# A change to a kernel

A Trainium2 kernel in raw Bass. Each change is traced through the code before it is run; then its result is given, and at the end why.

## The inputs

From the reference program:

~~~python
D_MODEL = 1024
BATCH = 1
SEQ = 512
DEPTH = 2
MIX_WIDTH = D_MODEL
MLA_HEADS = 8
MLA_NOPE_DIM = 64
MLA_ROPE_DIM = 32
MLA_V_DIM = 64
MLA_Q_LORA = 384
MLA_KV_LORA = 256
MLA_WIDTH = MLA_HEADS * MLA_V_DIM
ROPE_THETA = 10000.0
Q_BLOCK = 128
CONV_CH = MIX_WIDTH - MLA_WIDTH
CONV_GROUPS = 8
CONV_K = 31
IN_COLS = MLA_Q_LORA + MLA_KV_LORA + MLA_ROPE_DIM + 2 * CONV_CH
D_FF = 2816
FFN_CONV_K = 3
EPS = 1e-6
N_MIXERS = 2
N_SSD_LAYERS = (DEPTH + 1) // 2
N_HGRN_LAYERS = DEPTH // 2
SSD_EXPAND = 2
SSD_D_INNER = SSD_EXPAND * D_MODEL
SSD_HEAD_DIM = 64
SSD_N_HEADS = SSD_D_INNER // SSD_HEAD_DIM
SSD_N_GROUPS = 4
SSD_HEADS_PER_GROUP = SSD_N_HEADS // SSD_N_GROUPS
SSD_D_STATE = 128
SSD_CONV_WIDTH = 4
SSD_CHUNK = 128
SSD_BC_DIM = SSD_N_GROUPS * SSD_D_STATE
SSD_CONV_DIM = SSD_D_INNER + 2 * SSD_BC_DIM
SSD_IN_DIM = SSD_D_INNER + SSD_CONV_DIM + SSD_N_HEADS
HGRN_EXPAND = 128
HGRN_N_HEADS = D_MODEL // HGRN_EXPAND
HGRN_HEAD_V = D_MODEL // HGRN_N_HEADS
def setup_inputs(seed=0):
    out = dict(first_inputs(seed))
    for name, value in second_inputs(seed + 1).items():
        if name != "x":
            out[name + "_2"] = value
    return out
def setup_inputs(seed=0):
    import zlib
    import numpy as np
    out = dict(_drawn_inputs(seed))
    spreads = {}
    factors = {'g_mix': 8.0,
     'g_q': 8.0,
     'g_kv': 8.0,
     'b_dw_conv': 4.575,
     'g_conv_ln': 8.0,
     'b_conv_ln': 8.0,
     'g_ffn': 4.776,
     'b_dw_ffn': 4.981,
     'g_final': 2.945,
     'ssd_conv_b_2': 6.57,
     'ssd_d_2': 8.0,
     'ssd_norm_w_2': 8.0,
     'hgrn_norm_w_2': 8.0}
    for name, (base, spread) in spreads.items():
        noise = np.random.default_rng([zlib.crc32(name.encode()), seed]).standard_normal(out[name].shape)
        drawn = base * np.exp(spread * noise) if base else spread * noise
        out[name] = __import__('jax').numpy.asarray(drawn.astype(out[name].dtype))
    for name, factor in factors.items():
        out[name] = (out[name] * factor).astype(out[name].dtype)
    return out
~~~

## The kernel

This version passes the check below. Parts that the changes do not touch are left out, as marked.

~~~python
import math
from contextlib import ExitStack
import numpy as np
import concourse.bass as bass
from concourse import mybir
F32 = mybir.dt.float32
F32R = mybir.dt.float32r
I32 = mybir.dt.int32
U8 = mybir.dt.uint8
ALU = mybir.AluOpType
ACT = mybir.ActivationFunctionType
AX = mybir.AxisListType.X
P = 128
S = 512
TT = S // P
D = 1024
KD = D // P
# ... lines 18 to 30 left out
BLK = 8 * P
R = 4
# ... lines 33 to 52 left out
HF = F2 // 2
# ... lines 54 to 95 left out
B_DT = 0
B_G = 1
B_SO = B_G + GROUPS * GB
B_PQ = [B_SO + 2 * KD, 0]
B_ML = [B_PQ[0] + 1, 0]
B_PG = [B_ML[0] + 2 * F2, 0]
B_H = B_PG[0] + 9
B_HO = B_H + 4 * HH
B_PQ[1] = B_HO + KD
B_ML[1] = B_PQ[1] + 1
B_PG[1] = B_ML[1] + 2 * F2
NBLK = NB1 + B_PG[1] + 9
A_IN = 0
A_K = A_IN + W_IN
A_Q = A_K + HEADS // 2
A_WO = A_Q + HEADS
A_UP = A_WO + KD
A_DN = A_UP + 2 * FT
A_ALL = A_DN + KD
X_DT = DEPTH * A_ALL
X_G = X_DT + 1
X_SO = X_G + GROUPS * GB
X_ML = [X_SO + KD, 0]
X_PG = [X_ML[0] + 2 * (HF + KD), 0]
X_H = X_PG[0] + KD
X_HO = X_H + 4 * HH
X_ML[1] = X_HO + KD
X_PG[1] = X_ML[1] + 2 * (HF + KD)
CONV_T = ["B", "C", "x0", "x1", "x2", "x3"]
TILES = [(0, "dt")] + [(0, c) for c in CONV_T]
for _g in range(GROUPS):
    TILES += [(_g, f"z{_t}") for _t in range(GT)]
    if _g + 1 < GROUPS:
        TILES += [(_g + 1, c) for c in CONV_T]
TILE_AT = {k: n for n, k in enumerate(TILES)}
MISC = []
for _g in range(GROUPS):
    MISC += [("bt", _g, 0), ("cb", _g, 0)] + [("xt", _g, c) for c in range(TT)] + [("st", _g, 0)]
    MISC += [("st", _g, 1), ("st", _g, 2)]
    if _g:
# ... lines 136 to 141 stand in the diff
    es = ExitStack()
    with es:
        def sem(name):
            return es.enter_context(nc.semaphore(name))
        top = [16512]
        def at(name, shape, dt=F32, off=None):
            size = int(np.prod(shape[1:])) * mybir.dt.size(dt)
            if off is None:
                off = top[0]
                top[0] += (size + 31) // 32 * 32
            return nc.alloc_sbuf_tensor_at(name, shape, dt, offset=off), off
        w_raw, _ = at("w_raw", [P, R, BLK])
        w_hi, _ = at("w_hi", [P, R, BLK], F32R)
        w_lo, _ = at("w_lo", [P, R, BLK], F32R)
        xres, _ = at("xres", [P, KD, S])
        x_hi, o_xhi = at("x_hi", [P, KD, S], F32R)
        x_lo, o_xlo = at("x_lo", [P, KD, S], F32R)
        ident, _ = at("ident", [P, P])
        ones, _ = at("ones", [P, P])
        rope_cs, o_rope = at("rope_cs", [P, S])
        rstd, _ = at("rstd", [P, S])
        root, o_root = at("root", [P, S])
        ssum, o_ssum = at("ssum", [P, S])
        sq, o_sq = at("sq", [P, 2, S])
        ones_r, o_onr = at("ones_r", [P, P], F32R)
        prm, _ = at("prm", [P, NPRM, 1])
        negmax, _ = at("negmax", [P, 2, TT])
        rowinv, _ = at("rowinv", [P, TT])
        consts, _ = at("consts", [P, 8])
        epsc, turn, eps2 = consts[:, 0:1], consts[:, 1:2], consts[:, 2:3]
        spare = {ACT.Sqrt: consts[:, 4:5], ACT.Silu: consts[:, 5:6], ACT.Exp: consts[:, 6:7]}
        half_mean, _ = at("half_mean", [P, P], F32, o_rope)
        row, _ = at("row", [P, 6, TT], F32, o_rope + 512)
        lbt, o_lbt = at("lbt", [P, 3, HH])
        rowm, _ = at("rowm", [P, 2, TT], F32, o_lbt)
        ecol, _ = at("ecol", [P, 3], F32, o_lbt + 32)
        ebias, _ = at("ebias", [P, 2, 1], F32, o_lbt + 64)
        top[0] = (top[0] + 127) // 128 * 128
        big = top[0]
        v_sb, _ = at("v_sb", [P, TT, HEADS, VW], F32, o_xhi)
# ... lines 182 to 251 left out
        y_parts = ([(y2_hi[:, k, :], y0_lo[:, k, :] if k < 3 else y3_lo[:, 0, :]) for k in range(4)]
                   + [(x_hi[:, k, :], x_lo[:, k, :]) for k in (4, 5, 6, 7, 0, 1, 2, 3)]
# ... lines 254 to 264 left out
        pp_kept = [pp_rest[:, 0, :], pp_rest[:, 1, :], pp_rest[:, 2, :], pf[:, 0, :]]
# ... lines 266 to 269 left out
        o_hi, o_lo = x_hi, x_lo
# ... lines 271 to 288 left out
        ps = [es.enter_context(nc.psum_tensor(f"ps{i}", [P, S], F32)) for i in range(8)]
# ... lines 290 to 296 left out
        acc_ready = sem("acc_ready")
# ... lines 298 to 325 left out
        s_out, out_ready = sem("s_out"), sem("out_ready")
# ... lines 327 to 332 left out
                                                            sem("h_ready"))
        csb_done, csb_read, dec_ready, m_ready = sem("csb_done"), sem("csb_read"), sem("dec_ready"), sem("m_ready")
        yh_done, y_read, yz_ready = sem("yh_done"), sem("y_read"), sem("yz_ready")
        gsum_ready, root2_ready, y_norm, y_hi_ready, y_split = (sem("gsum_ready"), sem("root2_ready"), sem("y_norm"),
                                                               sem("y_hi_ready"), sem("y_split"))
        t_new, mean_done, xc_ready, lsq_ready, lsq_used = (sem("t_new"), sem("mean_done"), sem("xc_ready"), sem("lsq_ready"),
                                                           sem("lsq_used"))
        lnu_ready, ln_ready2, x2_split = sem("lnu_ready"), sem("ln_ready2"), sem("x2_split")
        relu_ready, ahi_ready, a_split = sem("relu_ready"), sem("ahi_ready"), sem("a_split")
        p_round, p_split, pp_done, psg_ready, ple_x, ple_hi = (sem("p_round"), sem("p_split"), sem("pp_done"), sem("psg_ready"),
                                                               sem("ple_x"), sem("ple_hi"))
        pp_moved = sem("pp_moved")
        sk_ready, q0_ready, qk_ready, fch_ready = sem("sk_ready"), sem("q0_ready"), sem("qk_ready"), sem("fch_ready")
        q2_ready, vT_ready, sg2_ready, vt_done, vt_ready = (sem("q2_ready"), sem("vT_ready"), sem("sg2_ready"),
                                                            sem("vt_done"), sem("vt_ready"))
        hd_done, lv_done, pred_done, lv6_ready = sem("hd_done"), sem("lv_done"), sem("pred_done"), sem("lv6_ready")
        off_done, off_ready = sem("off_done"), sem("off_ready")
        inv_ready = sem("inv_ready")
        o2_done, osq_ready, ov_ready, ost_done, o2_ready, ohi_ready, o2_split = (
            sem("o2_done"), sem("osq_ready"), sem("ov_ready"), sem("ost_done"), sem("o2_ready"), sem("ohi_ready"),
            sem("o2_split"))
        block = es.enter_context(nc.Block())
        @block.sync
        def _(sp):
            x_in = xT.rearrange("(t p) s -> p t s", p=P)
            sp.dma_start(wtmp[64:128, :].bitcast(I32), pos_d.to_broadcast([64, S])).then_inc(s_prm, 16)
            sp.dma_start(prm[:, 0:PL, 0], prm_d[:, 0:PL]).then_inc(s_prm, 16)
            sp.dma_start(w_raw[:, 0, :], wts[0]).then_inc(w_loaded[0], 16)
            sp.dma_start(xres[:, 0:4, :], x_in[:, 0:4, :]).then_inc(s_x, 16)
            sp.dma_start(w_raw[:, 1, :], wts[1]).then_inc(w_loaded[1], 16)
            sp.dma_start(xres[:, 4:8, :], x_in[:, 4:8, :]).then_inc(s_p, 16)
            sp.dma_start(prm[:, PL:, 0], prm_d[:, PL:]).then_inc(s_id, 16)
            sp.dma_start(ident[:, :], ident_d).then_inc(s_id, 16)
            for s in range(2, R):
                sp.dma_start(w_raw[:, s, :], wts[s]).then_inc(w_loaded[s], 16)
            with sp.Fori(1, NBLK // R) as i:
                for s in range(R):
                    sp.wait_ge(w_split[s], i)
                    sp.dma_start(w_raw[:, s, :], wts[i * R + s]).then_inc(w_loaded[s], 16)
            for s in range(NBLK % R):
# ... lines 373 to 382 stand in the diff
                s, i = n % R, n // R
                pool.wait_ge(w_loaded[s], i * 16 + 16)
                if i:
                    pool.wait_ge(w_used[s], i + s // (R - 1))
                a, b = slice(0, BLK // 2), slice(BLK // 2, BLK)
                nc.gpsimd.tensor_scalar(w_hi[:, s, a], w_raw[:, s, a], 1.0, 0.0, ALU.mult, ALU.add).then_inc(w_rounded[s], 1)
                nc.gpsimd.tensor_scalar(w_hi[:, s, b], w_raw[:, s, b], 1.0, 0.0, ALU.mult, ALU.add).then_inc(w_rounded[s], 1)
                pool.wait_ge(w_rounded[s], 2 * i + 1)
                nc.gpsimd.tensor_tensor(w_lo[:, s, a], w_raw[:, s, a], w_hi[:, s, a].bitcast(F32), ALU.subtract)
                pool.wait_ge(w_rounded[s], 2 * i + 2)
                nc.gpsimd.tensor_tensor(w_lo[:, s, b], w_raw[:, s, b], w_hi[:, s, b].bitcast(F32), ALU.subtract)
                pool.drain().then_inc(w_split[s], 1)
            def conv_steps(l):
                y1 = yconv[:, POOL_CH, :]
                for a in range(N_ADDS):
                    pool.wait_ge(tap_made, l * CONV_K + a + 2)
                    if a:
                        pool.wait_ge(ptap, l * N_ADDS + a)
                    nc.gpsimd.tensor_tensor(y1, y1, ptmp[:, a % 3, :], ALU.add).then_inc(ptap, 1)
                    yield
            for l in range(DEPTH):
                steps = conv_steps(l)
                for n in range(LBLK):
                    if l == 0 and n == 2:
                        pool.wait_ge(x_split, KD)
                    if n == O_UP + 2:
                        pool.wait_ge(x_split, l * 3 * KD + 2 * KD)
                    split(l * LBLK + n)
                    for _ in range(POOL_TAPS.get(n, 0)):
                        next(steps)
            for n in range(DEPTH * LBLK, NBLK):
                if n == DEPTH * LBLK + B_DT + 4:
                    pool.wait_ge(x_split, DEPTH * 3 * KD + 2 * KD)
                split(n)
        @block.tensor
        def _(pe):
            def block_in(n):
                s = n[1] % R
                pe.wait_ge(w_split[s], n[0] + (n[1] // R + 1))
                return s
            passed = [R - 1]
            def three(out, whi, wlo, xhi, xlo, first, last):
                mm = nc.tensor.matmul(out, whi, xhi, start=first, stop=False)
                if passed:
                    mm.then_inc(w_used[passed.pop(0)], 1)
                mm = nc.tensor.matmul(out, whi, xlo, start=False, stop=False)
                if passed:
                    mm.then_inc(w_used[passed.pop(0)], 1)
                return nc.tensor.matmul(out, wlo, xhi, start=False, stop=last)
# ... lines 432 to 449 left out
            def mixer_stat(l, k):
                pe.wait_ge(sum_ready, l * 6 + (k + 1))
                for tt in range(TT):
                    c = slice(tt * P, (tt + 1) * P)
# ... lines 454 to 471 left out
            with pe.Fori(0, DEPTH) as l:
                lb = l * (LBLK // R)
                entered = {}
                for t, kt in IN_STEPS:
# ... lines 476 to 485 left out
                    mm = three(ps[b][:, :], w_hi[:, s, kt * P:(kt + 1) * P], w_lo[:, s, kt * P:(kt + 1) * P],
                               x_hi[:, kt, :], x_lo[:, kt, :], kt == 0, kt == KD - 1)
# ... lines 488 to 495 left out
                    mm.then_inc(acc_ready, 1)
# ... lines 497 to 506 left out
                for i, b in enumerate(K_BANK):
                    if b < 4:
                        bank(b, l * BU[b] + 1)
                    for kt, s in ((0, s0), (1, s1)):
                        mm = three(ps[b][:, :], w_hi[:, s, i * P:(i + 1) * P], w_lo[:, s, i * P:(i + 1) * P],
                                   kv_hi[:, kt, :], kv_lo[:, kt, :], kt == 0, kt == KKV - 1)
                    mm.then_inc(acc_ready, 1)
                def query(h):
                    bank(0, l * BU[0] + 1)
                    s = block_in((lb, O_UQ + h // 2))
                    for kt in range(KQ):
                        c = (h % 2) * Q_LORA + kt * P
                        mm = three(ps[0][:, :], w_hi[:, s, c:c + P], w_lo[:, s, c:c + P],
                                   cq_hi[:, kt, :], cq_lo[:, kt, :], kt == 0, kt == KQ - 1)
                    mm.then_inc(acc_ready, 1)
                    if h % 2:
                        passed.append(s)
                def values(tt):
# ... lines 525 to 528 left out
                    for kt, s in ((0, s0), (1, s1)):
                        c = slice(tt * P, (tt + 1) * P)
                        mm = three(ps[4 - tt % 2][:, :], kv_hi[:, kt, c], kv_lo[:, kt, c], w_hi[:, s, S:], w_lo[:, s, S:],
# ... lines 532 to 549 left out
                def scores(h, kt):
# ... lines 551 to 561 left out
                    c = slice(kt * P, (kt + 1) * P)
                    out = ps[4 - kt % 2][:, :]
                    three(out, k_hi[:, h, c], k_lo[:, h, c], q_hi[:, h % 2, :], q_lo[:, h % 2, :], True, False)
# ... lines 565 to 615 left out
                def mixed(n, ms, kts):
                    half, m0 = W_O_ORDER[n]
                    for m in ms:
# ... lines 619 to 621 left out
                        for kt in kts:
# ... lines 623 to 628 left out
                            mm = three(ps[b][:, :], w_hi[:, wo[n], c:c + P], w_lo[:, wo[n], c:c + P], yh, yl,
                                       half == 0 and kt == 0, half == 1 and kt == 3)
                        if half:
                            mm.then_inc(acc_ready, 1)
# ... lines 633 to 663 left out
                for j in range(4):
                    bank(j, l * BU[j] + 1)
                    s = block_in((lb, O_UP + j))
                    for kt in range(KD):
# ... lines 668 to 673 left out
                        mm = three(ps[j][:, :], w_hi[:, s, kt * P:(kt + 1) * P], w_lo[:, s, kt * P:(kt + 1) * P],
                                   raw_hi[kt], raw_lo[kt], kt == 0, kt == KD - 1)
                    mm.then_inc(acc_ready, 1)
                    passed.append(s)
                with pe.Fori(1, FT // 2) as i:
                    for j in range(4):
                        pe.wait_ge(acc_free[j], l * BU[j] + i + uses[j])
                        s = block_in((lb + i, O_UP + j))
                        for kt in range(KD):
                            if j == 0:
                                pe.wait_ge(x_split, l * 3 * KD + (2 * KD + kt + 1))
                            mm = three(ps[j][:, :], w_hi[:, s, kt * P:(kt + 1) * P], w_lo[:, s, kt * P:(kt + 1) * P],
                                       x_hi[:, kt, :], x_lo[:, kt, :], kt == 0, kt == KD - 1)
                        mm.then_inc(acc_ready, 1)
# ... lines 688 to 690 left out
                for m in range(KD):
                    b = m % 4
                    bank(b, l * BU[b] + 1)
                    for kt in range(FT):
# ... lines 695 to 699 left out
                        mm = three(ps[b][:, :], w_hi[:, s, c:c + P], w_lo[:, s, c:c + P],
# ... lines 701 to 703 left out
                    mm.then_inc(acc_ready, 1)
# ... lines 705 to 710 left out
            def product(b, more, base, n, parts, first=True, last=True, ready=None, middle=None):
# ... lines 712 to 714 left out
                for kt, (ph, pl) in enumerate(parts):
# ... lines 716 to 719 left out
                    mm = three(ps[b][:, :], w_hi[:, s, kt * P:(kt + 1) * P], w_lo[:, s, kt * P:(kt + 1) * P], ph, pl,
                               first and kt == 0, last and kt == len(parts) - 1)
                if last:
                    mm.then_inc(acc_ready, 1)
                passed.append(s)
            x_parts = [(x_hi[:, kt, :], x_lo[:, kt, :]) for kt in range(KD)]
# ... lines 726 to 750 left out
            def tile_steps(names):
                for name in names:
# ... lines 753 to 755 left out
                    for kt in range(KD):
                        if n == 3:
                            pe.wait_ge(x_split, DEPTH * 3 * KD + KD + kt + 1)
                        mm = three(ps[n % 3][:, :], w_hi[:, s, kt * P:(kt + 1) * P], w_lo[:, s, kt * P:(kt + 1) * P],
                                   x_hi[:, kt, :], x_lo[:, kt, :], kt == 0, kt == KD - 1)
                        if kt == KD - 1:
                            mm.then_inc(acc_ready, 1)
# ... lines 763 to 773 left out
            def head_pair(g, p):
# ... lines 775 to 781 left out
                both = [(r, slice((r % 2) * HD, (r % 2 + 1) * HD)) for r in (2 * p, 2 * p + 1)]
                for tt in range(TT):
                    c = slice(tt * P, (tt + 1) * P)
# ... lines 785 to 795 left out
            def out_steps():
                for m in range(3):
                    bank2(m)
                    s = block_in((Q0, B_SO + m))
                    for kt in range(8):
                        if m == 0:
                            pe.wait_ge(y_split, kt + 1)
                        three(ps[m][:, :], w_hi[:, s, kt * P:(kt + 1) * P], w_lo[:, s, kt * P:(kt + 1) * P], *y_parts[kt],
# ... lines 804 to 815 left out
            for kt in range(KD):
# ... lines 817 to 821 left out
                for j, s in enumerate(first):
                    mm = three(ps[j][:, :], w_hi[:, s, kt * P:(kt + 1) * P], w_lo[:, s, kt * P:(kt + 1) * P],
                               x_hi[:, kt, :], x_lo[:, kt, :], kt == 0, kt == KD - 1)
                    if kt == KD - 1:
                        mm.then_inc(acc_ready, 1)
# ... lines 827 to 899 left out
            for k in (8, 12):
                for m in range(4):
                    if k == 8:
                        slots.append(block_in((Q0, B_SO + 4 + m)))
                    for kt in range(k, k + 4):
# ... lines 905 to 907 left out
                        mm = three(ps[m][:, :], w_hi[:, slots[m], c:c + P], w_lo[:, slots[m], c:c + P], *y_parts[kt],
                                   False, kt == 15)
                    if k == 12:
                        mm.then_inc(acc_ready, 1)
                        passed.append(slots[m])
            for n, (half, m) in list(enumerate(SO_ORDER))[8:]:
                product(m % 4, 0, Q0, B_SO + n, y_parts[8 * half:8 * half + 8], half == 0, half == 1,
                        None, 0 if m == 4 and not half else None)
            def p_products(L):
                pe.wait_ge(p_split, L * KP + KP)
                s = block_in((Q0, B_PQ[L]))
                for b in range(4):
                    bank2(b)
                    for kt in range(KP):
                        c = (b * KP + kt) * P
                        mm = three(ps[b][:, :], w_hi[:, s, c:c + P], w_lo[:, s, c:c + P], p_hi[:, kt, :], p_lo[:, kt, :],
# ... lines 924 to 937 left out
            def together(banks, base, n, waited, k):
# ... lines 939 to 941 left out
                for kt in range(KD):
                    pe.wait_ge(ln_ready2, 2 * k * KD + kt + 1)
                    for b, s in zip(banks, slots):
                        mm = nc.tensor.matmul(ps[b][:, :], w_hi[:, s, kt * P:(kt + 1) * P], x_hi[:, kt, :], start=kt == 0, stop=False)
                        if passed:
                            mm.then_inc(w_used[passed.pop(0)], 1)
                        mm = nc.tensor.matmul(ps[b][:, :], w_lo[:, s, kt * P:(kt + 1) * P], x_hi[:, kt, :], start=False, stop=False)
                        if passed:
                            mm.then_inc(w_used[passed.pop(0)], 1)
                    pe.wait_ge(x2_split, waited + kt + 1)
                    for b, s in zip(banks, slots):
                        mm = nc.tensor.matmul(ps[b][:, :], w_hi[:, s, kt * P:(kt + 1) * P], x_lo[:, kt, :], start=False,
                                              stop=kt == KD - 1)
                        if kt == KD - 1:
                            mm.then_inc(acc_ready, 1)
                            passed.append(s)
            def mlp(L):
                for hf in range(2):
                    before = list(ub)
                    n0 = B_ML[L] + hf * 2 * HF
                    if hf == 0:
                        for b in range(3):
                            bank2(b)
                        together(range(3), Q0, n0, L * 3 * KD, 2 * L)
                        product(3, 0, Q0, n0 + 3, x_parts)
                        for b in range(4):
                            ub[b] = before[b]
                    with pe.Fori(1 - hf, HF // 4) as q:
                        for j in range(4):
                            product(j, q, Q0 + q, n0 + j, x_parts)
                    for b in range(4):
                        ub[b] = before[b] + HF // 4
                    for m in range(KD):
                        for h2 in range(2):
                            product(m % 4, 0, Q0, n0 + HF + 2 * m + h2, a_parts[8 * h2:8 * h2 + 8], h2 == 0, h2 == 1,
                                    (a_split, 2 + (2 * L + hf) * HF + 8 * h2) if m == 0 else None,
                                    2 * L + 1 if hf and m == 4 and h2 == 0 else None)
                row_sums(2 * L + 1)
            GX, GP = [0, 1, 3, 4], [6, 7, 2, 6]
            def gate(L):
                def side(mm4, s):
                    for kt in range(KP):
                        c = (mm4 * KP + kt) * P
                        mm = three(ps[GP[mm4]][:, :], w_hi[:, s, c:c + P], w_lo[:, s, c:c + P], p_hi[:, kt, :], p_lo[:, kt, :],
                                   kt == 0, kt == KP - 1)
# ... lines 987 to 996 stand in the diff
                side(0, s)
                row_factors(2 * L + 1)
                for mm4 in (1, 2):
                    bank2(mm4)
                    side(mm4, s)
                pe.wait_ge(p_round, (L + 1) * (KP + 1))
                side(3, s)
                passed.append(s)
                bank2(3)
                together(GX[:3], Q0, B_PG[L] + 1, L * 3 * KD + KD, 2 * L + 1)
                gated(3)
                for m in range(4, KD):
                    bank2(m % 4)
                    gated(m)
            mlp(0)
            gate(0)
            def projecting(h):
                for j in range(4):
                    bank2(j)
                    s = block_in((Q0, B_H + 4 * h + j))
                    for kt in range(KD):
                        if h == 0 and j == 0:
                            pe.wait_ge(x2_split, 2 * KD + kt + 1)
                        mm = three(ps[j][:, :], w_hi[:, s, kt * P:(kt + 1) * P], w_lo[:, s, kt * P:(kt + 1) * P],
                                   xg_hi[:, kt, :], xg_lo[:, kt, :], kt == 0, kt == KD - 1)
                        if kt == KD - 1:
                            mm.then_inc(acc_ready, 1)
                            passed.append(s)
                        yield
            def projecting_out():
                slots = []
                for kt in range(HH):
                    pe.wait_ge(o2_split, kt + 1)
                    for j in range(3):
                        if kt == 0:
                            bank2(j)
                            slots.append(block_in((Q0, B_HO + j)))
                        s = slots[j]
                        mm = three(ps[j][:, :], w_hi[:, s, kt * P:(kt + 1) * P], w_lo[:, s, kt * P:(kt + 1) * P],
                                   o_hi[:, kt, :], o_lo[:, kt, :], kt == 0, kt == HH - 1)
                        if kt == HH - 1:
                            mm.then_inc(acc_ready, 1)
# ... lines 1039 to 1045 left out
            def recurrence(h, ahead):
# ... lines 1047 to 1052 left out
                for c in range(0, S, P):
                    for r in (0, P // 2):
                        n = slice(c + r, c + r + P // 2)
                        mm = nc.tensor.matmul(ps[6][r:r + P // 2, n], K[:, n], qT[:, n], start=True, stop=True)
                mm.then_inc(hd_done, 1)
                for v in range(DIAG):
# ... lines 1059 to 1066 left out
                    for c in range(0, S, P):
                        for r in (0, P // 2):
                            n = slice(c + r, c + r + P // 2)
# ... lines 1070 to 1103 left out
                for lt in range(TT):
                    c = slice(lt * P, (lt + 1) * P)
# ... lines 1106 to 1131 left out
        def _(act):
            def rounded(m, gain):
                nc.scalar.activation(x_hi[:, m, :], xres[:, m, :], ACT.Identity, bias=0.0, scale=gain).then_inc(x_round, 1)
# ... lines 1135 to 1145 left out
            for m in range(2):
                nc.scalar.activation(sq[:, m, :], xres[:, m, :], ACT.Square).then_inc(x_sq, 1)
# ... lines 1148 to 1153 left out
            for m in range(2, KD):
                square(m, m, xres[:, m, :])
            act.wait_ge(s_id, 32)
            with act.Fori(0, DEPTH) as l:
# ... lines 1158 to 1164 left out
                def taken(t, dst, gain, i, n):
                    act.wait_ge(acc_ready, l * A_ALL + (A_IN + t + 1))
# ... lines 1167 to 1172 left out
                def sigmoid(c):
                    act.wait_ge(gate_ready, l * CT + (c + 1))
                    nc.scalar.activation(sg_sb[:, :], g_sb[:, :], ACT.Sigmoid).then_inc(sig_ready, 1)
# ... lines 1176 to 1205 left out
                for h in range(HEADS):
                    r0 = (h % 2) * 64
                    act.wait_ge(acc_ready, l * A_ALL + (A_K + h // 2 + 1))
# ... lines 1209 to 1279 left out
                for m in range(KD):
                    act.wait_ge(x_new, l * 2 * KD + (m + 1))
                    nc.scalar.activation(raw_hi[m], xres[:, m, :], ACT.Identity, bias=0.0,
                                         scale=prm[:, pc + (L_GF + m), :]).then_inc(x_round, 1)
                    square(m, lq + (KKV + KQ + CT + m), xres[:, m, :])
                sqrt(ps[4], 4, D, epsc[:, :])
                table(ACT.Silu)
                def up_in(i):
                    for z in range(2):
                        if i < 2:
                            act.wait_ge(raw_scaled, l * 4 + (2 * i + z + 1))
                        else:
                            act.wait_ge(acc_ready, l * A_ALL + (A_UP + 2 * i + z + 1))
# ... lines 1293 to 1298 left out
                for m in range(KD):
                    act.wait_ge(xn_ready, l * KD + (m + 1))
                    nc.scalar.activation(x_hi[:, m, :], xn[:, m % 2, :], ACT.Copy).then_inc(x_round, 1)
# ... lines 1302 to 1314 left out
                for m in range(KD):
                    act.wait_ge(x_new, l * 2 * KD + (KD + m + 1))
                    rounded(m, prm[:, l * KD + (GN + KD + m), :])
                    square(m, lq + (KKV + KQ + CT + KD + m), xres[:, m, :])
# ... lines 1319 to 1323 left out
            for m in range(KD):
# ... lines 1325 to 1327 left out
                else:
                    act.wait_ge(acc_ready, X_DT + 3)
                AC.activation(x_hi[:, m, :], xres[:, m, :], ACT.Copy).then_inc(x_round, 1)
# ... lines 1331 to 1334 left out
            def tile_in(name):
# ... lines 1336 to 1338 left out
                else:
                    act.wait_ge(acc_ready, X_DT + n + 1)
# ... lines 1341 to 1459 left out
            def layer_norm(k):
                for m in range(KD):
# ... lines 1462 to 1464 left out
                    AC.activation(sq[:, m % 2, :], xres[:, m, :], ACT.Square).then_inc(lsq_ready, 1)
                def keep(b):
                    act.wait_ge(pp_done, k // 2 * KD + b + 1)
                    act.wait_ge(p_split, k // 2 * KP + KP)
                    AC.activation(pp_kept[b], ps[b][:, :], ACT.Copy).then_inc(pp_moved, 1)
                    act.drain().then_inc(acc_free[b], 1)
                if k % 2 == 0:
                    keep(0)
                act.wait_ge(lnu_ready, k * (KD + 1) + 1)
                AC.activation(ps[4][:, TT:2 * TT], row[:, 2, :], ACT.Sqrt, bias=eps2[:, :]).then_inc(root2_ready, 1)
                if k % 2:
                    act.wait_ge(pp_done, k // 2 * KD + 5)
                    AC.activation(rl[:, 0, :], ps[6][:, :], ACT.Copy).then_inc(p_round, 1)
                else:
                    keep(1)
                    keep(2)
                for m in range(KD):
                    act.wait_ge(lnu_ready, k * (KD + 1) + m + 2)
                    b = prm[:, C_LB + k * KD + m, :]
                    AC.activation(x_hi[:, m, :], xres[:, m, :], ACT.Identity, bias=b).then_inc(ln_ready2, 1)
                    if m == 1 and k % 2 == 0:
                        keep(3)
                for m in range(KD):
                    act.wait_ge(x2_split, (k + k // 2) * KD + m + 1)
                    AC.activation(xres[:, m, :], xres[:, m, :], ACT.Identity,
                                  bias=prm[:, C_LB + k * KD + m, :]).then_inc(ln_ready2, 1)
            def mlp(L):
                for hf in range(2):
                    with act.Fori(0, HF // 4) as q:
                        for j in range(4):
                            n = (2 * L + hf) * HF + j
                            act.wait_ge(acc_ready, q * 4 + (X_ML[L] + hf * (HF + KD) + j + 1))
                            act.wait_ge(a_split, q * 4 + (n + 1))
                            AC.activation(rl[:, j % 2, :], ps[j][:, :], ACT.Relu).then_inc(relu_ready, 1)
                            act.wait_ge(relu_ready, q * 4 + (n + 1))
                            AC.activation(a_hi[:, q * 4 + j, :], rl[:, j % 2, :], ACT.Square).then_inc(ahi_ready, 1)
            def gated_round(m):
                act.wait_ge(ple_x, m + 1)
                AC.activation(xg_hi[:, m, :], ps[GX[m % 4]][:, :], ACT.Copy).then_inc(ple_hi, 1)
            def gated_back(m):
                act.wait_ge(x2_split, 2 * KD + m + 1)
# ... lines 1506 to 1513 stand in the diff
                    AC.activation(sgp[:, m % 2, :] if 0 < m < 4 else ps[GX[m % 4]][:, :], ps[GX[m % 4]][:, :],
                                  ACT.Sigmoid).then_inc(psg_ready, 1)
                    if L == 0 and m:
                        gated_round(m - 1)
                    if L == 0 and m >= 2:
                        gated_back(m - 2)
                if L == 0:
# ... lines 1521 to 1526 stand in the diff
            gate(0)
            AC.dma_start(lev[:, :, :], lev_d).then_inc(s_id, 16)
            p_load(1)
            act.wait_ge(small_dve, 9)
            AC.activation(lbt[:, 0, :], lbt[:, 0, :], ACT.Exp).then_inc(small_act, 1)
            p_rounded(1)
            def forget(h):
                act.wait_ge(acc_ready, X_H + 4 * h + 1)
                if h:
                    act.wait_ge(fch_ready, h)
                AC.activation(sk[:, :], ps[0][:, :], ACT.Sigmoid, scale=-1.0).then_inc(sk_ready, 1)
            def query(h):
                act.wait_ge(acc_ready, X_H + 4 * h + 2)
                if h:
                    act.wait_ge(hd_done, h)
                AC.activation(qT[:, :], ps[1][:, :], ACT.Copy).then_inc(q2_ready, 1)
            def out_round(h):
                act.wait_ge(o2_ready, h + 1)
                AC.activation(o_hi[:, h, :], ov[:, :], ACT.Copy).then_inc(ohi_ready, 1)
            def recurrence(h):
                act.wait_ge(acc_ready, X_H + 4 * h + 3)
                if h:
                    act.wait_ge(vt_done, h)
                AC.activation(vT[:, :], ps[2][:, :], ACT.Copy).then_inc(vT_ready, 1)
                act.drain().then_inc(acc_free[2], 1)
                act.wait_ge(acc_ready, X_H + 4 * h + 4)
                AC.activation(sgh[:, h % 2, :], ps[3][:, :], ACT.Silu).then_inc(sg2_ready, 1)
                act.drain().then_inc(acc_free[3], 1)
                act.wait_ge(vt_done, h + 1)
                AC.activation(vt[:, :, :], ps[7][:, :].rearrange("p (t v) -> p t v", t=TT), ACT.Copy).then_inc(vt_ready, 1)
                if h:
                    out_round(h - 1)
                if h + 1 < HH:
                    forget(h + 1)
                    query(h + 1)
                act.wait_ge(lv_done, 8 * h + 7)
                act.wait_ge(pred_done, h * DIAG + DIAG)
                AC.activation(dg[0:P // 2, :, P // 2:], ps[4][0:P // 2, :].rearrange("p (t q) -> p t q", t=TT)[:, :, P // 2:],
                              ACT.Copy).then_inc(lv6_ready, 1)
                act.wait_ge(off_done, h * 2 + 2)
# ... lines 1567 to 1590 left out
        def _(dve):
            V = nc.vector
            def split_x(m, n, gain):
                dve.wait_ge(x_round, n + 1)
                V.scalar_tensor_tensor(x_lo[:, m, :], xres[:, m, :], gain, x_hi[:, m, :].bitcast(F32), ALU.mult,
# ... lines 1596 to 1628 left out
            r = slice(64, 128)
# ... lines 1630 to 1668 left out
            with dve.Fori(0, DEPTH) as l:
# ... lines 1670 to 1672 left out
                def acc(i):
                    dve.wait_ge(acc_ready, la + (i + 1))
# ... lines 1675 to 1888 left out
                def residual(m, b, index, n, gain, sqn, sums, total=ssum):
                    acc(index)
                    ins = V.tensor_tensor(xres[:, m, :], ps[b][:, :], xres[:, m, :], ALU.add)
# ... lines 1892 to 1896 left out
                def mixed_in(m):
                    b = W_O_BANK[m]
                    acc(A_WO + m)
                    V.tensor_tensor(xres[:, m, :], ps[b][:, :], xres[:, m, :], ALU.add).then_inc(x_new, 1)
# ... lines 1901 to 1903 left out
                for m in range(KD):
# ... lines 1905 to 1907 left out
                    V.scalar_tensor_tensor(raw_lo[m], xres[:, m, :], prm[:, pc + (L_GF + m), :], raw_hi[m].bitcast(F32),
# ... lines 1909 to 1912 left out
                def normal(m):
                    if m >= 2:
                        dve.wait_ge(x_split, l * 3 * KD + (2 * KD + m - 1))
                    V.scalar_tensor_tensor(xn[:, m % 2, :], xres[:, m, :], prm[:, pc + (L_GF + m), :], ps[4][:, :],
                                           ALU.mult, ALU.mult).then_inc(xn_ready, 1)
                def normal_split(m):
                    dve.wait_ge(x_round, l * 3 * KD + (2 * KD + m + 1))
                    V.tensor_tensor(x_lo[:, m, :], xn[:, m % 2, :], x_hi[:, m, :].bitcast(F32), ALU.subtract).then_inc(x_split, 1)
# ... lines 1921 to 1983 left out
            def normal_last(m):
                V.scalar_tensor_tensor(xres[:, m, :], xres[:, m, :], prm[:, GN + 2 * KD + m, :], ps[4][:, :], ALU.mult,
                                       ALU.mult).then_inc(xn_ready, 1)
            def normal_low(m):
                dve.wait_ge(x_round, (DEPTH * 3 + 1) * KD + m + 1)
                V.tensor_tensor(x_lo[:, m, :], xres[:, m, :], x_hi[:, m, :].bitcast(F32), ALU.subtract).then_inc(x_split, 1)
            def raw_factor_last(n):
                dve.wait_ge(acc_ready, X_DT + n + 1)
# ... lines 1992 to 2003 left out
            dve.wait_ge(acc_ready, X_DT + 1)
# ... lines 2005 to 2171 left out
            def add_to(m, index, scale):
                dve.wait_ge(acc_ready, index + m + 1)
                V.scalar_tensor_tensor(xres[:, m, :], xres[:, m, :], scale, ps[m % 4][:, :], ALU.mult, ALU.add)
                dve.drain().then_inc(acc_free[m % 4], 1)
            def add_centred(k, index, scale):
                H = KD // 2
                for m in range(H):
                    add_to(m, index, scale)
                    if m == 0:
                        V.tensor_copy(ps[5][:, :], xres[:, 0, :])
                    elif m < H - 1:
                        V.tensor_tensor(ps[5][:, :], ps[5][:, :], xres[:, m, :], ALU.add)
                    else:
                        V.tensor_tensor(ssum[:, :], ps[5][:, :], xres[:, m, :], ALU.add).then_inc(t_new, 1)
                dve.wait_ge(mean_done, 5 * k + 1)
                for m in range(H, KD):
                    V.scalar_tensor_tensor(xres[:, m, :], xres[:, m, :], scale, ps[4][:, :], ALU.mult, ALU.subtract)
                for m in range(H):
                    V.tensor_tensor(xres[:, m, :], xres[:, m, :], ps[4][:, :], ALU.subtract).then_inc(xc_ready, 1)
                dve.drain()
                def add_in(m):
                    ins = V.tensor_tensor(ssum[:, :] if m == KD - 1 else ps[6][:, :], ps[6][:, :] if m > 1 else xres[:, 0, :],
                                          xres[:, m, :], ALU.add)
# ... lines 2195 to 2205 left out
                for m in range(H, KD):
                    dve.wait_ge(acc_ready, index + m + 1)
                    V.tensor_tensor(xres[:, m, :], xres[:, m, :], ps[m % 4][:, :], ALU.add).then_inc(xc_ready, 1)
# ... lines 2209 to 2211 left out
            def layer_norm(k):
# ... lines 2213 to 2224 left out
                def scaled(m):
                    V.scalar_tensor_tensor(xres[:, m, :], xres[:, m, :], prm[:, C_LG + k * KD + m, :], ps[4][:, :], ALU.mult, ALU.mult)
                def low(m):
                    dve.wait_ge(ln_ready2, k * 2 * KD + m + 1)
                    V.scalar_tensor_tensor(x_lo[:, m, :], xres[:, m, :], prm[:, C_LB + k * KD + m, :],
                                           x_hi[:, m, :].bitcast(F32), ALU.add, ALU.subtract).then_inc(x2_split, 1)
                dve.wait_ge(mean_done, 5 * k + 4)
                scaled(0)
                dve.wait_ge(mean_done, 5 * k + 5)
                for m in range(KD):
                    dve.drain()
                    V.scalar_tensor_tensor(xres[:, m, :], ps[5][:, :], prm[:, C_LG + k * KD + m, :], xres[:, m, :], ALU.mult,
                                           ALU.add).then_inc(lnu_ready, 1)
                    if m:
                        low(m - 1)
                    if m + 1 < KD:
                        scaled(m + 1)
                low(KD - 1)
            def mlp(L):
                for hf in range(2):
                    dve.drain()
                    with dve.Fori(0, HF // 4) as q:
                        for j in range(4):
                            n = (2 * L + hf) * HF + j
                            dve.wait_ge(relu_ready, q * 4 + (n + 1))
                            V.tensor_tensor(sqf[:, j % 2, :], rl[:, j % 2, :], rl[:, j % 2, :], ALU.mult).then_inc(acc_free[j], 1)
                            dve.drain()
                            dve.wait_ge(ahi_ready, q * 4 + (n + 1))
                            V.tensor_tensor(a_lo[:, q * 4 + j, :], sqf[:, j % 2, :], a_hi[:, q * 4 + j, :].bitcast(F32),
                                            ALU.subtract).then_inc(a_split, 1)
                    dve.wait_ge(ln_ready2, (2 * L + 1) * 2 * KD)
                    if hf == 0:
                        for m in range(KD):
                            add_to(m, X_ML[L] + HF, ALPHA)
                    else:
                        add_centred(2 * L + 1, X_ML[L] + HF + KD + HF, 1.0)
            def gated_rest(m):
                dve.wait_ge(ple_hi, m + 1)
                V.tensor_tensor(xg_lo[:, m, :], ps[GX[m % 4]][:, :], xg_hi[:, m, :].bitcast(F32), ALU.subtract).then_inc(x2_split, 1)
            GX, GP = [0, 1, 3, 4], [None, 7, 2, 6]
# ... lines 2265 to 2271 stand in the diff
                    gx = ps[GX[m % 4]][:, :]
                    if m < 4:
                        dve.wait_ge(pp_done, L * KD + 4 + m + 1)
                        if m:
                            V.tensor_tensor(gx, sgp[:, m % 2, :], ps[GP[m]][:, :], ALU.mult)
                        else:
                            V.tensor_tensor(gx, gx, rl[:, 0, :], ALU.mult)
                    else:
                        dve.wait_ge(pp_moved, L * 4 + m - 3)
                        V.tensor_tensor(gx, gx, pp_kept[m - 4], ALU.mult)
                    dve.drain()
                    if L == 0:
                        V.tensor_tensor(gx, gx, xres[:, m, :], ALU.add).then_inc(ple_x, 1)
                        if m:
                            gated_rest(m - 1)
                    else:
                        V.tensor_tensor(xres[:, m, :], gx, xres[:, m, :], ALU.add).then_inc(out_ready, 1)
                        dve.drain().then_inc(ple_x, 1)
# ... lines 2290 to 2295 stand in the diff
            layer_norm(1)
            gate(0)
            V.tensor_tensor(lbt[:, 0, :], prm[:, C_LOW:C_LOW + HH, 0], prm[:, C_LOW:C_LOW + HH, 0], ALU.subtract).then_inc(small_dve, 1)
            dve.wait_ge(small_act, 7)
            V.reciprocal(lbt[:, 1, :], lbt[:, 0, :])
            dve.drain()
            V.tensor_tensor(lbt[:, 0, :], lbt[:, 0, :], lbt[:, 1, :], ALU.mult)
            dve.drain()
            V.tensor_tensor(lbt[:, 1, :], lbt[:, 0, :], lbt[:, 0, :], ALU.subtract)
            dve.drain()
            V.tensor_scalar(lbt[:, 2, :], lbt[:, 1, :], -1.0, 1.0, ALU.mult, ALU.add)
            dve.drain()
            V.tensor_scalar(lbt[:, 0, :], lbt[:, 2, :], -1.0, None, ALU.mult)
            dve.wait_ge(s_id, 64)
            dve.drain()
            def halves(t, v):
                x = t.rearrange("p (n two m) -> p n two m", two=2, m=1 << v)
                return x[:, :, 0, :], x[:, :, 1, :]
            def decays(h, v):
                d = fch[:, h % 2, FOFF[v]:FOFF[v + 1]].rearrange("p (n two) -> p n two", two=2)
                return d[:, :, 0], d[:, :, 1]
            def prepare(h):
                dve.wait_ge(sk_ready, h + 1)
                V.tensor_scalar(kw[:, h % 2, :], sk[:, :], lbt[:, 2, h:h + 1], None, ALU.mult).then_inc(acc_free[0], 1)
                V.tensor_scalar(fch[:, h % 2, 0:S], sk[:, :], lbt[:, 0, h:h + 1], 1.0, ALU.mult, ALU.add).then_inc(fch_ready, 1)
                dve.wait_ge(q2_ready, h + 1)
                dve.drain()
                V.tensor_tensor(qw[:, h % 2, :], ps[1][:, :], fch[:, h % 2, 0:S], ALU.mult).then_inc(q0_ready, 1)
            def chain(h, v):
                even, odd = decays(h, v)
                dve.drain()
                return V.tensor_tensor(fch[:, h % 2, FOFF[v + 1]:FOFF[v + 2]], even, odd, ALU.mult)
            def widen(h, v):
                even, odd = decays(h, v)
                klo, kup = halves(kw[:, h % 2, :], v)
                qlo, qup = halves(qw[:, h % 2, :], v)
                n, m = S >> (v + 1), 1 << v
                dve.wait_ge(lv_done, 8 * h + v + 1)
                V.tensor_tensor(qup, qup, even.unsqueeze(2).to_broadcast([P, n, m]), ALU.mult)
# ... lines 2335 to 2362 left out
            def recurrence(h):
# ... lines 2364 to 2370 left out
                for r in (slice(0, P // 2), slice(P // 2, P)):
# ... lines 2372 to 2428 left out
def lay_out(ins):
# ... lines 2430 to 2480 left out
    for l in range(DEPTH):
# ... lines 2482 to 2487 left out
        for hf in range(2):
            c = slice(hf * HF * P, (hf + 1) * HF * P)
# ... lines 2490 to 2539 left out
~~~

## The check

Each version is built for the chip and then run in the instruction-level simulator with its race detector on. The run must end, and the outputs must be finite and agree with the reference within bounds. A version can fail by a data race, a semaphore race, a deadlock, NaN or inf, wrong values, a read of memory that it has not written, or a refusal by the build. The simulator fills memory that was never written with NaN and refuses most reads of bytes that still belong to an earlier tile.

## Change 1, to the kernel above

~~~diff
--- before.py
+++ after.py
@@ -136,6 +136,7 @@
         MISC.append(("sum", _g - 1, 0))
 MISC.append(("sum", GROUPS - 1, 0))
 MISC_AT = {k: n for n, k in enumerate(MISC)}
+COL_HALVES = [slice(0, S // 2), slice(S // 2, S)]
 LAST_SHARES = [[0, 0, 4, 4], [4, 2, 4, 4], [2, 0, 0, 0]]
 SO_ORDER = [(half, m) for m0 in (0, 4) for half in range(2) for m in range(m0, m0 + 4)]
 def program(nc, xT, wts, prm_d, pos_d, ident_d, tri_d, lev_d, pT, out):
@@ -373,10 +374,13 @@
                 sp.wait_ge(w_split[s], NBLK // R)
                 sp.dma_start(w_raw[:, s, :], wts[NBLK // R * R + s]).then_inc(w_loaded[s], 16)
             x_out = out.rearrange("(t p) s -> p t s", p=P)
-            for m in range(KD):
+            for m in range(KD - 1):
                 sp.wait_ge(out_ready, m + 1)
                 sp.dma_start(x_out[:, m, :], xres[:, m, :]).then_inc(s_out, 16)
-            sp.wait_ge(s_out, KD * 16)
+            for i, c in enumerate(COL_HALVES):
+                sp.wait_ge(out_ready, KD + i)
+                sp.dma_start(x_out[:, KD - 1, c], xres[:, KD - 1, c]).then_inc(s_out, 16)
+            sp.wait_ge(s_out, (KD + 1) * 16)
         @block.gpsimd
         def _(pool):
             def split(n):
@@ -987,10 +991,11 @@
                     mm.then_inc(pp_done, 1)
                 def gated(m):
                     s = block_in((Q0, B_PG[L] + 1 + m))
-                    for kt in range(KD):
-                        mm = three(ps[GX[m % 4]][:, :], w_hi[:, s, kt * P:(kt + 1) * P], w_lo[:, s, kt * P:(kt + 1) * P],
-                                   x_hi[:, kt, :], x_lo[:, kt, :], kt == 0, kt == KD - 1)
-                    mm.then_inc(acc_ready, 1)
+                    for c in COL_HALVES if L == 1 and m == KD - 1 else [slice(0, S)]:
+                        for kt in range(KD):
+                            mm = three(ps[GX[m % 4]][:, c], w_hi[:, s, kt * P:(kt + 1) * P], w_lo[:, s, kt * P:(kt + 1) * P],
+                                       x_hi[:, kt, c], x_lo[:, kt, c], kt == 0, kt == KD - 1)
+                        mm.then_inc(acc_ready, 1)
                     passed.append(s)
                 s = block_in((Q0, B_PG[L]))
                 bank2(0)
@@ -1506,8 +1511,13 @@
                 AC.activation(xres[:, m, :], ps[GX[m % 4]][:, :], ACT.Copy)
                 act.drain().then_inc(acc_free[m % 4], 1)
             GX = [0, 1, 3, 4]
+            def last_sigmoid():
+                for i, c in enumerate(COL_HALVES):
+                    act.wait_ge(acc_ready, X_PG[1] + KD + i)
+                    gx = ps[GX[(KD - 1) % 4]][:, c]
+                    AC.activation(gx, gx, ACT.Sigmoid).then_inc(psg_ready, 1)
             def gate(L):
-                for m in range(KD):
+                for m in range(KD if L == 0 else KD - 1):
                     act.wait_ge(acc_ready, X_PG[L] + m + 1)
                     if L * KD + m >= 2:
                         act.wait_ge(ple_x, L * KD + m - 1)
@@ -1521,6 +1531,8 @@
                     gated_round(KD - 1)
                     gated_back(KD - 2)
                     gated_back(KD - 1)
+                else:
+                    last_sigmoid()
             layer_norm(0)
             mlp(0)
             layer_norm(1)
@@ -2265,7 +2277,7 @@
             def gate(L):
                 dve.drain()
                 dve.wait_ge(ln_ready2, (2 * L + 2) * 2 * KD)
-                for m in range(KD):
+                for m in range(KD if L == 0 else KD - 1):
                     dve.wait_ge(psg_ready, L * KD + m + 1)
                     if m == 0:
                         dve.wait_ge(p_round, (L + 1) * (KP + 1))
@@ -2290,6 +2302,17 @@
                         dve.drain().then_inc(acc_free[m % 4], 1)
                 if L == 0:
                     gated_rest(KD - 1)
+                else:
+                    last_gate()
+            def last_gate():
+                m = KD - 1
+                dve.wait_ge(pp_moved, 4 + m - 3)
+                for i, c in enumerate(COL_HALVES):
+                    dve.wait_ge(psg_ready, KD + m + 1 + i)
+                    gx = ps[GX[m % 4]][:, c]
+                    V.tensor_tensor(gx, gx, pp_kept[m - 4][:, c], ALU.mult)
+                    dve.drain()
+                    V.tensor_tensor(xres[:, m, c], gx, xres[:, m, c], ALU.add).then_inc(out_ready, 1)
             add_centred(0, X_SO, ALPHA)
             layer_norm(0)
             mlp(0)
~~~

### Trace

1. The diff, hunk by hunk.
- Constants: `COL_HALVES` = columns 0:256 and 256:512.
- Sync: the store of m = 7 becomes two DMAs of `xres[:, 7, c]`, waiting on `out_ready` 8 and 9; the final `s_out` wait becomes 144.
- TensorE `gated(m)`: for L = 1, m = 7 there are two accumulation groups into `ps[GX[3]]` = `ps[4]`, one per half, each incrementing `acc_ready`.
- ScalarE: new `last_sigmoid()`, an in-place Sigmoid on `ps[4][:, c]`, waiting on `acc_ready` and incrementing `psg_ready`; the L = 1 loop ends at m = 6.
- ScalarE: `last_sigmoid()` is called at the end of `gate(1)`.
- VectorE: the L = 1 loop ends at m = 6.
- VectorE: new `last_gate()`, touching `ps[4][:, c]`, `pp_kept[3]`, `xres[:, 7, c]`, `pp_moved`, `psg_ready`, `out_ready`.

2. Geometry. `ps[i]` is `[P, S]` fp32: 512 × 4 = 2048 bytes per partition. The Trainium skill, "PSUM — Partial Sum Buffer", gives a bank as 2 KiB, so `ps[4]` is the size of one bank. Half 0 is bytes 0 to 1023 and half 1 is bytes 1024 to 2047 of it, both on all 128 partitions, hence all four quadrants. No new SBUF or PSUM is allocated.

3. `acc_ready` counts. Let X = `X_PG[1]`. In `gate(1)`, `together` gives X+1 to X+3, `gated(3)` X+4, `gated(4)` to `gated(6)` X+5 to X+7. `gated(7)` now gives X+8 after half 0 and X+9 after half 1. `last_sigmoid` waits for `X_PG[1] + KD + i` = X+8 and X+9. All printed increments sit on matmuls, and the Trainium skill, "TensorE: Matmul & The Clock Gate", states that matmuls start and end in program order, so X+8 means half 0 is complete. `X_PG[1]` is the last constant of the `X_` list, so no printed constant is shifted by the extra increment. The counts agree.

4. `psg_ready`. L = 0 gives 1 to 8; L = 1, m = 0 to 6, gives 9 to 15; the halves give 16 and 17. `last_gate` waits for `KD + m + 1 + i` = 8 + 7 + 1 + i = 16 and 17. Each value belongs to one Sigmoid on ScalarE, so these waits are met by the intended instruction.

5. `out_ready` and `s_out`. VectorE gives 1 to 7 for m = 0 to 6, then 8 and 9 in `last_gate`. Sync waits for m + 1 = 1 to 7, then `KD + i` = 8 and 9. Seven whole stores and two half stores make 9 × 16 = 144 = `(KD + 1) * 16`. The half-0 store reads `xres[:, 7, 0:256]` while VectorE may write `xres[:, 7, 256:512]`: disjoint SBUF bytes. The DRAM halves are disjoint too, each row a contiguous run of 1024 bytes. The wait at 144 is the full total and is reachable.

6. Does half 1's `start=True` spoil half 0's sum? `three` passes `first = kt == 0` for each half. That matmul clears the written-bits of the whole bank but leaves the data. Half 0's 24 matmuls precede it in program order, and nothing accumulates into half 0 afterwards. Half 1's first matmul overwrites its columns and sets their bits, and the other 23 add. Both sums are right as values.

7. What orders ScalarE's half-0 Sigmoid against TensorE's half-1 matmuls? TensorE after half 0:
`mm.then_inc(acc_ready, 1)`, then straight into the next `c`, with `three(ps[GX[m % 4]][:, c], ...)` for kt = 0 to 7.
The loop has no wait between the halves: `block_in` and `bank2(m % 4)` come before both. ScalarE:
`act.wait_ge(acc_ready, X_PG[1] + KD + i)` with i = 0, then `AC.activation(gx, gx, ACT.Sigmoid)` on `ps[4][:, 0:256]`.
The increment to X+8 releases ScalarE at the moment TensorE proceeds with 24 more matmuls into `ps[4][:, 256:512]`. ScalarE does not wait for X+9 before its first activation, and TensorE does not wait for `psg_ready` 16. The bytes differ, but the bank and quadrants are the same. The Trainium skill, "PSUM — Partial Sum Buffer", states that two engines on one bank and quadrant collide even at disjoint columns, and that guarding has to go by bank, not by address. Could an earlier ScalarE wait imply X+9? Its last loop trip, m = 6, waits for `acc_ready` X+7 and `ple_x` 13, which VectorE gives after m = 4 of L = 1. Neither depends on half 1. The pair is unordered: a bank conflict on `ps[4]`.

8. The same question for VectorE. With i = 0, `dve.wait_ge(psg_ready, 16)` is followed by a read and write of `ps[4][:, 0:256]` and a second read of it. Value 16 implies only X+8, so these accesses are unordered against the half-1 matmuls. ScalarE's i = 1 Sigmoid waits only for X+9, not for `out_ready` 8, so it is unordered against VectorE's half-0 work on the same bank as well. That adds two more pairs on `ps[4]`.

9. Removed waits. The m = 7 trip on ScalarE waited for `ple_x` ≥ 14 (m = 5 done). That trip wrote PSUM in place, not `sgp`, since `0 < m < 4` is false. The previous user of `ps[4]` in this gate is m = 3; TensorE's `bank2(3)` precedes `gated(7)`, and VectorE increments `acc_free[m % 4]` after a drain. The body of `bank2` and the condition over that increment are left out; the diff changes neither for m = 3. The m = 7 trip on VectorE also gave `ple_x` 16 and possibly `acc_free[3]`; the highest printed `ple_x` wait is now 13, and `gated(7)` is the last call of TensorE's `gate`. No printed wait is left unreachable.

10. Operands and neighbours in `last_gate`. `pp_moved` ≥ 4 + 7 − 3 = 8 equals the old `L * 4 + m - 3`, given by `keep(3)`, which writes `pp_kept[3]` = `pf[:, 0, :]`. Each `tensor_tensor` has one PSUM input and fp32 writes. The `dve.drain()` separates the multiply from the add that reads `gx`. The i = 1 multiply touches other columns than the i = 0 add, on the same engine. `xres[:, 7, :]` is covered by `ln_ready2` at the top of `gate`. `last_gate` is defined before `gate` is called. These operands are legal and written beforehand.

11. Weighing. The counts, the operands and the accumulation flags hold, so the build should accept the kernel and no hang is in sight. The fault met first is in step 7: ScalarE's Sigmoid on the first half of `ps[4]` against TensorE's writes to the second half of that bank, with no semaphore between them on any schedule. The pairs of step 8 follow. The Trainium skill does not say how finely the race detector tracks PSUM; a tracker by bytes alone would see disjoint columns and correct values. The check names bank conflicts as races, so the forecast is a data race on `ps[4]`.

Verdict before the run: it fails with a data race (chance of passing: 14 in 100).

### Result

The version failed with a data race.

~~~text
PsumBankConflict: PSUM bank conflict (core 0): Activation READ(ps4) and the earlier PE WRITE(ps4) both use PSUM bank 4, partitions 0-31, and nothing orders them: the earlier instruction is PE instruction #12178 and engine Activation is only synchronized with PE instructions through #12159.
Prior Instruction I-13835 :  PE Matmult out=[dt.float32@ps4_set+256:[[512, 128], [1, 256]]] in=[dt.float32r@x_hi_53_set+3328:[[4096, 128], [1, 256]], dt.float32r@w_hi_50_set+768:[[4096, 128], [1, 128]]] start_tensor_calc=False stop_tensor_calc=False tile_size=(128, 128) tile_position=(0, 0) 
Current Instruction I-17267 : ACT Activation wait:S[acc_ready]>=373 out=[dt.float32@ps4_set:[[512, 128], [1, 256]]] in=[dt.float32@ps4_set:[[512, 128], [1, 256]], 0, 1, 0] func=ActivationFunctionType.Sigmoid  update:S[psg_ready]++1
~~~

## Trying a fix

Step 7 found this: "PE Matmult" #12178 writes `ps4` from column 256, and "ACT Activation", released by `acc_ready` 373 (X+8), takes columns 0:256 while synchronized only through #12159. Step 8's two pairs share the cause. The halves need separate banks: `ps[7]` is idle after m = 1.

~~~diff
--- before.py
+++ after.py
@@ -138,4 +138,5 @@
 MISC_AT = {k: n for n, k in enumerate(MISC)}
 COL_HALVES = [slice(0, S // 2), slice(S // 2, S)]
+LAST_BANKS = [4, 7]
 LAST_SHARES = [[0, 0, 4, 4], [4, 2, 4, 4], [2, 0, 0, 0]]
 SO_ORDER = [(half, m) for m0 in (0, 4) for half in range(2) for m in range(m0, m0 + 4)]
@@ -994,5 +995,6 @@
                     for c in COL_HALVES if L == 1 and m == KD - 1 else [slice(0, S)]:
                         for kt in range(KD):
-                            mm = three(ps[GX[m % 4]][:, c], w_hi[:, s, kt * P:(kt + 1) * P], w_lo[:, s, kt * P:(kt + 1) * P],
+                            b = LAST_BANKS[1] if c.start else GX[m % 4]
+                            mm = three(ps[b][:, c], w_hi[:, s, kt * P:(kt + 1) * P], w_lo[:, s, kt * P:(kt + 1) * P],
                                        x_hi[:, kt, c], x_lo[:, kt, c], kt == 0, kt == KD - 1)
                         mm.then_inc(acc_ready, 1)
@@ -1515,5 +1517,5 @@
                 for i, c in enumerate(COL_HALVES):
                     act.wait_ge(acc_ready, X_PG[1] + KD + i)
-                    gx = ps[GX[(KD - 1) % 4]][:, c]
+                    gx = ps[LAST_BANKS[i]][:, c]
                     AC.activation(gx, gx, ACT.Sigmoid).then_inc(psg_ready, 1)
             def gate(L):
@@ -2310,5 +2312,5 @@
                 for i, c in enumerate(COL_HALVES):
                     dve.wait_ge(psg_ready, KD + m + 1 + i)
-                    gx = ps[GX[m % 4]][:, c]
+                    gx = ps[LAST_BANKS[i]][:, c]
                     V.tensor_tensor(gx, gx, pp_kept[m - 4][:, c], ALU.mult)
                     dve.drain()
~~~

Half 0 stays in `ps[4]` and half 1 goes to `ps[7]`, so all three unordered pairs use different banks, with every count unchanged. The new risk is an earlier user of `ps[7]`: VectorE reads it at m = 1, and `bank2(3)` before `gated(7)` likely waits for `acc_free[3]` of m = 3, which comes later on VectorE. `row_factors` is left out but precedes `gated`. A hidden later fault seems unlikely. Chance of passing: 90 in 100.

The patched version passed the check.

The run confirms the four edits together: with half 1 in `ps[7]`, the check passes; the patched version was not run on a chip. This cures the fault, adds no wait, and keeps both half stores and the overlap of the halves. It gives up only the idleness of `ps[7]`. Read from the code alone, that the bank is free rests on a guess at the left-out body of `bank2`, which the forecast marks as likely; the pass with the race detector on supports it. No other printed place needs mending.

## Why change 1 failed

The rule that decides comes from the Trainium skill, "PSUM — Partial Sum Buffer": two engines on one bank and quadrant at the same time collide even at disjoint columns. On a chip (not run) that page gives a collision error and wrong reads. Before the change, the tile's single `acc_ready` increment followed all of its matmuls, so no reader entered the bank while TensorE still wrote it.

The trace in hindsight. Step 7 decided it. Two side statements are false, and neither changes the verdict. Step 9 calls the condition over the `acc_free` increment left out, but line 2290 in the diff directly follows the printed line 2289 at the same indent, inside the `else:` of `if L == 0:`, so in L = 1 that increment comes at every m of the loop. Step 11 says that the check names bank conflicts as races, but the check lists a data race and does not mention banks. The result settles the doubt of step 11: the detector tracks PSUM by bank and partition range, not by bytes alone. The message reports one conflict only, so the pairs of step 8 stand on the code; the patched version puts the halves in different banks, so it lacks them. Step 9 rested on the left-out body of `bank2`; the patched version drops the same m = 7 trips and ends without a hang.

To carry over. When a PSUM tile is split by columns so that a reader can start on the first part early, check whether the parts share a 2 KiB bank on the same partitions. If they do, any two accesses to that bank and quadrant by different engines must be ordered, in either direction and reads against reads included, or each part needs a bank of its own.
